# A change to a kernel

A Trainium2 kernel in raw Bass. Each change is traced through the code before it is run; then its result is given, and at the end why.

## The inputs

From the reference program:

~~~python
D_MODEL = 1024
BATCH = 1
SEQ = 1024
DEPTH = 2
DEC_BATCH = 8
DEC_SEQ = 8
PAST_LEN = 1024
PAGE_SIZE = 128
HEAD_DIM = 64
N_EVEN = (DEPTH + 1) // 2
N_ODD = DEPTH // 2
NSA_HEADS = 8
NSA_KV = 2
NSA_REP = NSA_HEADS // NSA_KV
CMP_STRIDE = 16
CMP_BLOCK = 2 * CMP_STRIDE
CMP_HIDDEN = 2 * HEAD_DIM
SEL_BLOCK = 64
N_SELECT = 16
WINDOW = 512
Q_BLOCK = 128
ROPE_DIM = HEAD_DIM // 4
ROPE_THETA = 500000.0
RWKV_HEADS = 8
RWKV_WIDTH = RWKV_HEADS * HEAD_DIM
LORA_W = 64
LORA_A = 64
LORA_G = 128
RWKV_GN_EPS = 64e-5
GLA_HEADS = 4
GLA_DK = D_MODEL // 2 // GLA_HEADS
GLA_DV = D_MODEL // GLA_HEADS
GLA_RANK = 16
GLA_TAU = 16.0
GLA_CHUNK = 64
D_FF = ((8 * D_MODEL // 3 + 255) // 256) * 256
NSA_Q = NSA_HEADS * HEAD_DIM
NSA_KVW = 3 * 2 * NSA_KV * HEAD_DIM
NSA_IN = NSA_Q + NSA_KVW + 3 * NSA_HEADS
RWKV_IN = 3 * RWKV_WIDTH + LORA_W + LORA_A + LORA_G
EVEN_IN = NSA_IN + RWKV_IN
MIX_WIDTH = NSA_Q + RWKV_WIDTH
GLA_KW = GLA_HEADS * GLA_DK
GLA_VW = GLA_HEADS * GLA_DV
~~~

The reference program's inputs, by name, type and shape:

~~~text
x_prompt: float32 [1, 1024, 1024]
x_sample: float32 [8, 8, 1024]
cache_nsa_kv: float32 [1, 80, 128, 4, 2, 64]
cache_nsa_win: float32 [1, 8, 512, 2, 2, 64]
state_rwkv: float32 [1, 8, 8, 64, 64]
state_rwkv_shift: float32 [1, 8, 1792]
state_gla: float32 [1, 8, 4, 128, 256]
page_table: int32 [8, 8]
norm_mix: float32 [2, 1024]
norm_ffn: float32 [2, 1024]
w_in_even: float32 [1, 1024, 3096]
nsa_qnorm: float32 [1, 64]
nsa_knorm: float32 [1, 3, 64]
cmp_w1: float32 [1, 2, 32, 64, 128]
cmp_w2: float32 [1, 2, 128, 64]
cmp_pe: float32 [1, 2, 32, 64]
rwkv_mu: float32 [1, 1792]
rwkv_w0: float32 [1, 512]
rwkv_wB: float32 [1, 64, 512]
rwkv_a0: float32 [1, 512]
rwkv_aB: float32 [1, 64, 512]
rwkv_gB: float32 [1, 128, 512]
rwkv_kk: float32 [1, 512]
rwkv_ka: float32 [1, 512]
rwkv_rk: float32 [1, 8, 64]
rwkv_ln_w: float32 [1, 512]
rwkv_ln_b: float32 [1, 512]
w_out_even: float32 [1, 1024, 1024]
w_in_odd: float32 [1, 1024, 3088]
gla_gate_up: float32 [1, 16, 512]
gla_gate_b: float32 [1, 512]
gla_norm: float32 [1, 256]
w_out_odd: float32 [1, 1024, 1024]
ffn_gate: float32 [2, 1024, 2816]
ffn_up: float32 [2, 1024, 2816]
ffn_down: float32 [2, 2816, 1024]
~~~

## The kernel

This version passes the check below. Parts that the changes do not touch are left out, as marked.

~~~python
from contextlib import ExitStack
import numpy as np
import concourse.bass as bass
from concourse import mybir
F32 = mybir.dt.float32
F32R = mybir.dt.float32r
I32 = mybir.dt.int32
BF16 = mybir.dt.bfloat16
ALU = mybir.AluOpType
ACT = mybir.ActivationFunctionType
AX = mybir.AxisListType.X
ds = bass.ds
P = 128
D = 1024
KT = D // P
NP = 1024
NB, SS = 8, 8
NS = NB * SS
TOK = NP + NS
HD = 64
FF = 2816
FT = FF // P
PARTS = ((0, 5), (5, 5), (10, 4), (14, 4), (18, 4))
CH = ((0, 384), (384, 384), (768, 320))
NCMP = 63
NSEL = 17
NEG = -1e30
KSETS = 3
QK = 512 + KSETS * P
NSAW = QK + KSETS * P + 24
RT = 14
EPS = 1e-6
GN_EPS = 64e-5
def _constants():
    i = np.arange(P)
    t64, c64 = i[:, None] % 64, np.arange(64)[None, :]
    same8 = (t64 // 8) == (c64 // 8)
    parts = {
        "ident": np.eye(P),
        "ones": np.ones((P, P)),
        "upto": (c64 >= t64) * 1.0,
        "upto8": (c64 >= t64) * same8 * 1.0,
        "bcol": np.broadcast_to((np.arange(8)[:, None] == c64[0][None, :] // 8) * 1.0, (P, 8, 64)),
        "brow": (t64 // 8 == np.arange(8)[None, :]) * 1.0,
        "scan": np.broadcast_to(np.where(np.arange(TOK) < NP, np.arange(TOK) % 64, np.arange(TOK) % 8)[None, :] != 0, (P, TOK)) * 1.0,
        "blk": (i[:, None] // 64 == i[None, :] // 64) * 1.0,
        "causal": np.where(i[None, :] <= i[:, None], 0.0, NEG),
        "window": np.where(i[None, :] > i[:, None], 0.0, NEG),
        "cmpmask": np.where(16 * np.arange(NCMP)[None, None, :] + 31 <= (i[:, None] + 128 * np.arange(8)[None, :])[:, :, None], 0.0, NEG),
        "seen": (i[:, None] >= 31) * 1.0,
        "id2": (t64 == c64) * 1.0,
        "below": (c64 < t64) * 1.0,
        "above": (c64 > t64) * 1.0,
        "below8": (c64 < t64) * same8 * 1.0,
        "above8": (c64 > t64) * same8 * 1.0,
        "smask": np.where(np.arange(8)[None, :] <= i[:, None] % 8, 0.0, NEG),
        "swmask": np.where(np.arange(8)[None, :] > i[:, None] % 8, 0.0, NEG),
        "selmap": ((16 * i[:, None] <= 64 * np.arange(NSEL)[None, :] + 63) & (16 * i[:, None] + 31 >= 64 * np.arange(NSEL)[None, :]) & (i[:, None] < NCMP)) * 1.0,
        "samerow": ((i[:, None] // 32 == i[None, :] // 32) & (i[:, None] % 8 == i[None, :] % 8)) * 1.0,
        "blkid": np.broadcast_to(np.arange(NSEL)[None, :] * 1.0, (P, NSEL)),
    }
    half = 8
    inv = (np.float32(500000.0) ** (-np.arange(half, dtype=np.float32) / np.float32(half))).astype(np.float32)
    pos = np.concatenate([np.arange(NP), 1024 + np.arange(NS) % SS, np.zeros(64)]).astype(np.float32)
    ang = pos[:, None] * inv[None, :]
    rope = np.concatenate([np.cos(ang), np.sin(ang)], axis=1).reshape(9, P, 16).transpose(1, 0, 2)
    parts["rope"] = rope
    return {k: np.ascontiguousarray(v, dtype=np.float32) for k, v in parts.items()}
GLA_CONST = ("ident", "ones", "upto", "upto8", "bcol", "brow", "scan")
PARAMS = (("mix", 16), ("ffn", 16), ("mu", 14), ("w0", 4), ("a0", 4), ("kk", 4), ("ka", 4), ("rk", 4),
# ... lines 71 to 76 stand in the diff
        self.waited = {}
    def mark(self, instruction):
        instruction.then_inc(self.sem, 1)
    def next(self, engine, n=1):
        who = str(engine.engine)
        self.waited[who] = self.waited.get(who, 0) + n
        engine.wait_ge(self.sem, self.waited[who])
def signals(nc, ctx, prefix, listed):
    return names(**{n: Signal(nc, ctx, prefix + n) for n in listed.split()})
def allocate(nc, ctx):
    sb = lambda name, shape: ctx.enter_context(nc.sbuf_tensor(name, shape, F32))
    sem = lambda n: ctx.enter_context(nc.semaphore(n))
    param = sb("param", [P, sum(n for _, n in PARAMS)])
    col, at = {}, 0
    for name, n in PARAMS:
        col[name] = param[:, at:at + n]
        at += n
    with ExitStack() as whole:
        resid = whole.enter_context(nc.sbuf_tensor("resid", [P, KT, TOK], F32))
    low = ctx.enter_context(nc.sbuf_tensor("resid_low", [P, KT, TOK], F32R))
    g = names(nc=nc, param=param, col=col, resid=resid, resid_low=low, mean=sb("mean", [P, P]))
    g.next_sum = g.next_square = None
    g.norm_signals = signals(nc, ctx, "norm_", "squares squared mean_ready root_ready rounded lowered summed next_squared next_summed normed")
    g.split_signals = signals(nc, ctx, "split_", "high both early")
    g.const_here, g.tokens_moved = sem("const_here"), sem("tokens_moved")
    g.window_copied, g.resid_stored, g.resid_back = sem("window_copied"), sem("resid_stored"), sem("resid_back")
    g.acts_here = [sem(f"acts_here{i}") for i in range(KT)]
    g.x_here, g.param_here = [sem(f"x_here{c}") for c in range(3)], sem("param_here")
    g.ff_sems = names(**{n: sem("ff_" + n) for n in (
        "gate_here", "up_here", "down_here0", "down_here1", "gate_hi", "up_hi", "down_hi", "gate_lo", "up_lo", "down_lo",
        "gate_done", "up_done", "down_done", "silu_done", "gate_out", "up_out", "down_out", "hid_ready")})
    g.out_sems = names(**{n: sem("wo_" + n) for n in ("here0", "here1", "hi", "lo", "done", "out")})
    g.ps = ctx.enter_context(nc.psum_tensor("ps", [P, 8, 512], F32))
    return g
def allocate_mixer(g, ctx, shapes):
    sb = lambda name, shape: ctx.enter_context(g.nc.sbuf_tensor(name, shape, F32))
    layer = g.layer
    const = sb(f"const{layer}", [P, sum(int(np.prod(s[1:])) for s in shapes.values())])
    items, at = {}, 0
    for name, s in shapes.items():
        n = int(np.prod(s[1:]))
        v = const[:, at:at + n]
        items[name] = v.rearrange("p (a b) -> p a b", b=s[2]) if len(s) == 3 else v
        at += n
    with ExitStack() as whole:
        act = whole.enter_context(g.nc.sbuf_tensor(f"act{layer}", [P, KT, TOK], F32))
    act_high = None
    if layer == 0:
        ctx.enter_context(g.nc.sbuf_tensor("act_place", [P, KT, TOK], F32))
    else:
        act_high = ctx.enter_context(g.nc.sbuf_tensor("act_high", [P, KT, TOK], F32R))
    m = names(nc=g.nc, next_sum=g.next_sum, next_square=g.next_square, const=const, tokens_moved=g.tokens_moved, resid_low=g.resid_low, resid_stored=g.resid_stored, resid_back=g.resid_back, spilled=g.spilled, col=g.col, resid=g.resid, mean=g.mean, ps=g.ps, norm_signals=g.norm_signals,
              const_here=g.const_here, acts_here=g.acts_here, x_here=g.x_here, param_here=g.param_here, layer=layer, act=act, act_high=act_high, shapes=shapes, **items)
    return m
def load_inputs(g, d):
    nc = g.nc
    with nc.Block() as block:
        @block.sync
        def _(sp):
            for c, (o, n) in enumerate(CH):
                sp.dma_start(g.resid[:, :, o:o + n], d.x[:, :, o:o + n]).then_inc(g.x_here[c], 16)
                if c == 0:
                    sp.dma_start(g.param[:, :], d.param).then_inc(g.param_here, 16)
        @block.gpsimd
        def _(pool):
            pool.memset(g.mean[:, :], 1.0 / D)
def products(pe, g, bank, hi, lo, k, xh, xl, first, last):
    passes = ((hi, xh), (lo, xh), (hi, xl))
    for i, (w, x) in enumerate(passes):
        for c, (o, n) in enumerate(CH):
            mm = pe.matmul(g.ps[:, bank + c, 0:n], w[:, k, :], x[:, o:o + n],
# ... lines 148 to 474 left out
def nsa_project(g, d, rw, c):
# ... lines 476 to 482 left out
    with ExitStack() as ctx:
# ... lines 484 to 494 left out
        product, squared, summed, root, scaled = sem("product"), sem("squared"), sem("summed"), sem("root"), sem("scaled")
# ... lines 496 to 529 left out
        def _(pe):
            def project(t, R):
                b = 3 * (t % 2)
                if t >= 2:
                    pe.wait_ge(scaled, t - 1)
# ... lines 535 to 554 left out
            def turn(t, R):
# ... lines 556 to 558 left out
                for j in range(7):
                    mm = pe.transpose(g.ps[:, 6 + j // 4, (j % 4) * P:(j % 4) * P + R], qk[t % 2][0:R, j * P:j * P + P],
                                      g.ident[0:R, 0:R])
# ... lines 562 to 571 left out
        def _(act):
# ... lines 573 to 580 left out
            for t, R in tiles:
# ... lines 582 to 590 left out
                if t >= 1:
                    act.wait_ge(scaled, t)
# ... lines 593 to 600 left out
        def _(dve):
# ... lines 602 to 623 left out
            for t, R in tiles:
# ... lines 625 to 641 left out
                dve.tensor_tensor(v, v, rn[0:R, 0, :].unsqueeze(2).to_broadcast([R, H, HD]), ALU.mult).then_inc(scaled, 1)
# ... lines 643 to 677 left out
def nsa_compress(g, d, c):
    nc = g.nc
    with ExitStack() as ctx:
# ... lines 681 to 709 left out
        def _(pe):
# ... lines 711 to 718 left out
            def hidden(s):
# ... lines 720 to 728 left out
                if s == 0:
                    pe.wait_ge(rows_here, 16 * 16)
                    for x in range(4):
                        for i in range(4):
                            mm = pe.transpose(g.ps[:, 4 + x, i * P:(i + 1) * P], rows[:, i, x, :], g.ident)
# ... lines 734 to 841 left out
def nsa_prompt(g, d):
# ... lines 843 to 848 left out
        return len(keys(t, part)) + part
    steps = [(y, a, min(4, 2 * size(y) - a)) for y in range(len(pairs)) for a in range(0, 2 * size(y), 4)]
    of_pair = [[x for x, s in enumerate(steps) if s[0] == y] for y in range(len(pairs))]
    with ExitStack() as ctx:
        sem = lambda s: ctx.enter_context(nc.semaphore("na_" + s))
        sb = lambda s, shape, dt=F32: ctx.enter_context(nc.sbuf_tensor("na_" + s, shape, dt))
        idle = g.resid[:, :, :].rearrange("p a n -> p (a n)")
        prob = [idle[:, 0:2048].rearrange("p (a n) -> p a n", n=1024), idle[:, 2048:3584].rearrange("p (a n) -> p a n", n=768)]
        probT = [idle[:, 3584:5632].rearrange("p (s n) -> p s n", n=P), idle[:, 5632:7168].rearrange("p (s n) -> p s n", n=P)]
        top = sb("top", [P, 4, 2])
        total = sb("total", [P, 4, 2])
        weight = sb("weight", [P, 4, 2])
        masks = sb("masks", [P, 3, P], BF16)
        cmpmask = sb("cmpmask", [P, 8, NCMP], BF16)
        scored, maxed, expd, scaled = sem("scored"), sem("maxed"), sem("expd"), sem("scaled")
        turned, moved = sem("turned"), sem("moved")
        masks_ready, blank, summed, stored = sem("masks_ready"), sem("blank"), sem("summed"), sem("stored")
        block = ctx.enter_context(nc.Block())
        ident, causal, window = (masks[:, x, :] for x in range(3))
        @block.sync
        def _(sp):
            sp.dma_start(g.pt[:, :], d.pages).then_inc(g.pt_here, 16)
            sp.wait_ge(g.pt_here, 16)
            for b in range(4):
                load_past(g, d, sp, b)
            sp.dma_start(g.newv[:, :, 0:2 * P], d.kv[NP:TOK, 512:768].rearrange("(b q) c -> q b c", q=SS)).then_inc(g.small_here, 16)
            sp.dma_start(d.gate_rows, g.gates[0:NS, 8, :]).then_inc(g.gates_out, 16)
            sp.wait_ge(g.gates_out, 16)
            for i in range(4):
                for b2 in range(2):
                    for h in range(8):
                        r0 = 64 * b2 + 8 * h
                        sp.dma_start(g.gate[r0:r0 + 8, i, :], d.gate_rows[(2 * i + b2) * 8:(2 * i + b2) * 8 + 8, 3 * h:3 * h + 3])\
                          .then_inc(g.small_here, 16)
            for b in range(4):
                sp.wait_ge(g.past_here[b], 9 * 16)
            sp.wait_ge(g.small_here, 65 * 16)
        @block.gpsimd
        def _(pool):
            for x in range(2):
                pool.memset(prob[1][:, x, 640 + NCMP:768], 0.0).then_inc(blank, 1)
        @block.tensor
        def _(pe):
            def scores(y):
                t, r, part = pairs[y]
                if y >= 1:
                    pe.wait_ge(expd, 2 * y)
                ks = keys(t, part)
                lo, n = ks[0] * P, len(ks) * P
                over = {len(ks) - 1: causal}
                if part == 1 and t >= 4:
                    over[0] = window
                f = [slice(64 * gr, 64 * gr + 64) for gr in range(2)]
                q = [g.qT[f[gr], r, t * P:t * P + P] for gr in range(2)]
                for a in range(0, n, 512):
                    m = min(512, n - a)
                    inside = [j for j in over if a <= j * P < a + m]
                    for gr in range(2):
                        mm = pe.matmul(g.ps[:, 2 * gr + a // 512, 0:m], q[gr], g.kT[f[gr], 1 + part, lo + a:lo + a + m], start=True, stop=not inside)
                for a in range(0, n, 512):
                    inside = [j for j in over if a <= j * P < a + min(512, n - a)]
                    for j in inside:
                        for gr in range(2):
                            mm = pe.matmul(g.ps[:, 2 * gr + a // 512, j * P - a:j * P - a + P], ident, over[j], start=False, stop=(j == inside[-1]))
                if part == 1:
                    out = [g.ps[:, 2 * gr + 1, 256:256 + NCMP] for gr in range(2)]
                    for gr in range(2):
                        pe.matmul(out[gr], q[gr], g.kcT[f[gr], 8, :], start=True, stop=False, skip_group_check=True)
                    for gr in range(2):
                        mm = pe.matmul(out[gr], ident, cmpmask[:, t, :], start=False, stop=True, skip_group_check=True)
                mm.then_inc(scored, 1)
            def turn(x):
# ... lines 921 to 929 stand in the diff
                    mm = pe.transpose(g.ps[:, 4 + x % 2, (j - a) * P:(j - a) * P + P], prob[part][:, gr, at:at + P], g.ident)
                mm.then_inc(turned, 1)
            def values(y):
                t, r, part = pairs[y]
                n = size(y)
                pe.wait_ge(moved, of_pair[y][-1] + 1)
                if r == 0 and part == 0 and t >= 2:
                    pe.wait_ge(stored, t - 1)
                for s in range(n):
                    for gr in range(2):
                        if part == 1 and s == n - 1:
                            v = g.vc[:, 8, gr, :]
                        else:
                            v = g.vtok[:, keys(t, part)[s], (1 + part) * P + 64 * gr:(1 + part) * P + 64 * gr + 64]
# ... lines 944 to 949 stand in the diff
                if y + 1 < len(pairs):
                    scores(y + 1)
                xs = of_pair[y]
                for x in xs[0:2]:
                    turn(x)
                if y >= 1:
                    values(y - 1)
                for x in xs[2:]:
                    turn(x)
            values(len(pairs) - 1)
        @block.scalar
        def _(act):
            def exponent(y, gr):
                t, r, part = pairs[y]
                i = 2 * y + gr
                n = len(keys(t, part)) * P
                b = 2 * gr
                act.wait_ge(maxed, i + 1)
                if y >= 2:
                    act.wait_ge(turned, of_pair[y - 2][-1] + 1)
                x = prob[part][:, gr, :]
                s = g.ps[:, b:b + 2, :].rearrange("p a n -> p (a n)")[:, 0:n]
                a = act.activation(x[:, 0:n], s, ACT.Exp, bias=top[:, i % 4, 0:1], accum_out=total[:, i % 4, 0:1])
                if part == 1:
                    a = act.activation(x[:, 640:640 + NCMP], g.ps[:, b + 1, 256:256 + NCMP], ACT.Exp, bias=top[:, i % 4, 1:2],
                                       accum_out=total[:, i % 4, 1:2])
                a.then_inc(expd, 1)
            def move(x):
                y, a, n = steps[x]
                part = pairs[y][2]
                act.wait_ge(turned, x + 1)
                if y >= 2:
                    act.wait_ge(summed, y - 1)
                act.activation(probT[part][:, a:a + n, :], g.ps[:, 4 + x % 2, 0:n * P].rearrange("p (a b) -> p a b", b=P), ACT.Copy)\
                   .then_inc(moved, 1)
            act.wait_ge(blank, 2)
            exponent(0, 0)
            exponent(0, 1)
            for y in range(len(pairs)):
                xs = of_pair[y]
                for gr in range(2):
                    for x in xs[gr:gr + 1]:
                        move(x)
                    if y + 1 < len(pairs):
                        exponent(y + 1, gr)
                for x in xs[2:]:
                    move(x)
        @block.vector
        def _(dve):
            def maxima(y, gr):
                t, r, part = pairs[y]
                i = 2 * y + gr
                n = len(keys(t, part)) * P
                b = 2 * gr
                dve.wait_ge(scored, y + 1)
                if y >= 2:
                    dve.wait_ge(expd, i - 3)
                s = g.ps[:, b:b + 2, :].rearrange("p a n -> p (a n)")[:, 0:n]
                m = dve.tensor_reduce(top[:, i % 4, 0:1], s, AX, ALU.max, negate=True)
                if part == 1:
                    m = dve.tensor_reduce(top[:, i % 4, 1:2], g.ps[:, b + 1, 256:256 + NCMP], AX, ALU.max, negate=True)
                m.then_inc(maxed, 1)
            def weights(y, gr):
                t, r, part = pairs[y]
                i = 2 * y + gr
                dve.wait_ge(expd, i + 1)
                gate = lambda c: g.gates[:, t, 3 * (4 * gr + r) + c:3 * (4 * gr + r) + c + 1]
                n = len(keys(t, part)) * P
                dve.reciprocal(weight[:, i % 4, 0:1 + part], total[:, i % 4, 0:1 + part])
                dve.drain()
                x = prob[part][:, gr, :]
                m = dve.tensor_scalar(x[:, 0:n], x[:, 0:n], weight[:, i % 4, 0:1], gate(1 + part), ALU.mult, ALU.mult)
# ... lines 1022 to 1024 left out
                m.then_inc(scaled, 1)
# ... lines 1026 to 1032 left out
            dve.tensor_copy(ident, g.ident)
# ... lines 1034 to 1050 left out
def nsa_sample(g, d):
    nc = g.nc
    with ExitStack() as ctx:
# ... lines 1054 to 1086 left out
        def _(pe):
# ... lines 1088 to 1111 left out
            def turn_compressed(i):
                pe.wait_ge(cmp_norm, i + 1)
                pe.transpose(g.ps[0:NCMP, 3, 256:256 + P], prob[:, 1536 + 16:1536 + 16 + NCMP], g.ident).then_inc(cmp_turned, 1)
# ... lines 1115 to 1120 left out
            def turn(i):
                pe.wait_ge(expd, i + 1)
                for a in range(14):
                    if a < 12:
                        mm = pe.transpose(g.ps[:, 4 + a // 4, (a % 4) * P:(a % 4) * P + P], prob[:, a * P:a * P + P], g.ident)
                    else:
                        c = 1536 + 8 * (a - 12)
                        mm = pe.transpose(g.ps[0:8, 7, (a - 12) * P:(a - 12) * P + P], prob[:, c:c + 8], g.ident)
# ... lines 1129 to 1147 left out
            def turn_output(i):
# ... lines 1149 to 1151 left out
                pe.transpose(g.ps[0:64, 7, 256:256 + P], o[:, :], g.ident).then_inc(o_turned, 1)
# ... lines 1153 to 1288 left out
def rwkv_mix(g, d, late):
    nc = g.nc
    with ExitStack() as ctx:
        sb = lambda s, shape: ctx.enter_context(nc.sbuf_tensor("rw_" + s, shape, F32))
        kept = lambda s, shape: late.enter_context(nc.sbuf_tensor("rw_" + s, shape, F32, side="right"))
        two = lambda s, shape: [sb(f"{s}{i}", shape) for i in range(2)]
        idle = g.resid[:, :, :]
# ... lines 1296 to 1301 left out
        b = names(
# ... lines 1303 to 1308 left out
            ar=[ar0[:, :, :, :], idle[:, 0:2, :].rearrange("p a (c x t) -> p (a c x t)", x=1, t=64).rearrange("p (c x t) -> p c x t", x=2, t=64)],
            spare=[ar0[:, :, :, :].rearrange("p c x t -> p (c x t)")[:, 0:TOK], idle[:, 0, :]],
            raw=[sb("raw", [P, TOK])[:, :], idle[:, 2, :]],
            v=[sb("v", [P, TOK])[:, :], idle[:, 3, :]],
            bt=[sb("bt", [P, TOK])[:, :], idle[:, 4, :]],
            kt=[sb("kt", [P, TOK])[:, :], idle[:, 5, :]],
            bonus=[sb("bonus", [P, TOK])[:, :], idle[:, 6, :]],
            y=[sb("y", [P, TOK])[:, :], idle[:, 7, :]],
# ... lines 1317 to 1323 left out
        h = signals(nc, ctx, "rh_", "scored masked tokens powers wg_ready wg_out u_ready u_out y_ready y_out s_ready s_out m8_s "
                    "lowered mixed squared rooted logged summed decayed factored spared bonus_in centered scaled shifted")
# ... lines 1326 to 1328 left out
        taken = [ctx.enter_context(nc.semaphore(f"rw_taken{i}")) for i in range(2)]
        rwkv_features(g, d, b, s, w_here, small, st_here, sq, rs)
        rwkv_heads(g, d, b, h, w_here, st_here, stored, y_stored, filled, taken)
        g.finished = range(s.product.sem.num, taken[1].num + 1)
# ... lines 1333 to 1526 left out
def rwkv_heads(g, d, b, s, w_here, st_here, stored, y_stored, filled, taken):
    nc = g.nc
    halves = [slice(0, 64), slice(64, P)]
    BANK = (2, 4)
# ... lines 1531 to 1544 left out
    place, count = {}, [0, 0]
    for j in range(4):
        for name, x in fills(j):
            place[j, name] = (x, count[x])
            count[x] += 1
    bank = lambda j, name: BANK[place[j, name][0]]
    mixed, squared, rooted, logged, summed, decayed = s.mixed, s.squared, s.rooted, s.logged, s.summed, s.decayed
    factored, spared, bonus_in, centered, scaled, shifted = s.factored, s.spared, s.bonus_in, s.centered, s.scaled, s.shifted
    def full(eng, j, name):
        x, n = place[j, name]
        eng.wait_ge(filled[x], n + 1)
    def free(eng, j, name):
        x, n = place[j, name]
        if n:
            eng.wait_ge(taken[x], n)
    def consumed(eng, j, name):
        x, n = place[j, name]
        eng.wait_ge(taken[x], n + 1)
    def fill_done(j, name, instruction):
        instruction.then_inc(filled[place[j, name][0]], 1)
    def took(j, name, instruction):
        instruction.then_inc(taken[place[j, name][0]], 1)
# ... lines 1567 to 1572 left out
    with nc.Block() as block:
# ... lines 1574 to 1603 left out
        def _(pe):
            def scores(j, i):
# ... lines 1606 to 1609 left out
                for c in range(n):
                    t = slice(64 * (c0 + c), 64 * (c0 + c) + 64)
                    art = ar[:, c0 + c, :, :].rearrange("p a t -> p (a t)")
                    for x, left in enumerate((bt, kt)):
                        for h in halves:
                            o = 256 * (c % 2) + P * x
                            pe.matmul(g.ps[h, c // 2, o:o + P], left[h, t], art[h, :], start=True, stop=True)
                    for h in halves:
                        pe.matmul(g.ps[h, 6, 64 * c:64 * c + 64], art[h, 0:64], bt[h, t], start=True, stop=True)
                for q in reversed(range(0, n, 2)):
                    m = min(2, n - q)
                    t = slice(64 * (c0 + q), 64 * (c0 + q + m))
                    if m == 2:
                        both = ar[:, c0 + q:c0 + q + 2, :, :].rearrange("p c a t -> p (c a t)")[:, 64:192]
                        pe.transpose(g.ps[:, 3 + q, 0:P], both, g.ident)
                    pe.transpose(g.ps[0:64, 3 + q, 0:P], ar[:, c0 + q, 0, :], g.ident)
                    for x, src in enumerate((bt, kt, v)):
                        mm = pe.transpose(g.ps[0:64 * m, 3 + q, P * x + P:P * x + 2 * P], src[:, t], g.ident)
# ... lines 1628 to 1652 left out
                    for c, f, to in tiles:
                        mm = pe.matmul(g.ps[to, c % 2, at + 64:at + P], b.lowi[f, c, :], up_[f, c, 1, :] if level else g.id2[f, :], start=True, stop=True)
                    if level < last:
                        for c, f, to in tiles:
                            mm = pe.matmul(g.ps[to, 5 + c % 2, at // 2:at // 2 + 64], up_[f, c, 0, :], b.low[f, c, :], start=True, stop=True)
                (s.wg_ready if level == 6 else s.powers).mark(mm)
            def through(j, i, c):
                up_, wg, st = b.up[ring(j, i)], b.wg[ring(j, i)], b.st[j % 2]
                if (j, i, c) != (0, 0, 0):
                    s.s_out.next(pe)
                    if c == 0:
                        s.y_out.next(pe)
                if i == 4:
                    s.wg_out.next(pe)
                    pe.wait_ge(st_here, 16 * (j + 1))
                pu = g.ps[:, 7, 0:64]
                for h in halves:
                    pe.matmul(pu[h, :], up_[h, c, 1, :], wg[h, c, 1, :], start=True, stop=False)
                if i == 4:
                    for q in range(NB):
                        for h in halves:
                            mm = pe.matmul(pu[h, :], b.m8[h, 0, q, :], b.st8[h, q, :], start=False, stop=(q == NB - 1))
                else:
                    for h in halves:
                        mm = pe.matmul(pu[h, :], wg[h, c, 0, :], st[h, :], start=False, stop=True)
                s.u_ready.mark(mm)
            def update(j, i, c):
                c0 = RWKV_GROUPS[i][0]
                tok, tri = b.tok[ring(j, i)], b.tri[ring(j, i)]
                s.u_out.next(pe)
                if i == 4:
                    pe.wait_ge(taken[0], sum(x == 0 for k in range(j + 1) for name, x in fills(k) if "bonus" not in name or k < j))
                if i == 4:
                    for q in range(NB):
                        ps = g.ps[:, BANK[0], 64 * q:64 * q + 64]
                        for h in halves:
                            pe.matmul(ps[h, :], b.m8[h, 2, q, :], b.u[h, :], start=True, stop=False)
                        for h in halves:
                            pe.matmul(ps[h, :], b.m8[h, 1, q, :], tok[h, c, 3, :], start=False, stop=False)
                        for h in halves:
                            mm = pe.matmul(ps[h, :], g.id2[h, :], b.st8[h, q, :], start=False, stop=True)
                else:
                    ps = g.ps[:, 7, 64:P]
                    for h in halves:
                        pe.matmul(ps[h, :], tok[h, c, 1, :], b.u[h, :], start=True, stop=False)
                    for h in halves:
                        mm = pe.matmul(ps[h, :], tok[h, c, 2, :], tok[h, c, 3, :], start=False, stop=True)
                s.s_ready.mark(mm)
                if i == 4:
                    s.m8_s.next(pe)
                py = g.ps[:, 7, 256 + 64 * c:256 + 64 * c + 64]
                for h in halves:
                    pe.matmul(py[h, :], b.u[h, :], tri[h, c, 1, :], start=True, stop=False)
                for h in halves:
                    pe.matmul(py[h, :], tok[h, c, 3, :], tri[h, c, 3, :], start=False, stop=False)
                if i == 4:
                    for q in range(NB):
                        for h in halves:
                            mm = pe.matmul(py[h, :], b.st8[h, q, :], b.m8[h, 1, q, :], start=False, stop=(q == NB - 1))
                else:
                    for h in halves:
                        mm = pe.matmul(py[h, :], b.st[j % 2][h, :], b.ar[j % 2][h, c0 + c, 1, :], start=False, stop=True)
                s.y_ready.mark(mm)
            def project(j, what, c, k0, k1):
                n = 5 + 3 * j + "krv".index(what)
                name = f"{what}{c}"
                o, m = CH[c]
                if k0 == 0:
                    if c == 0:
                        pe.wait_ge(w_here[n % 2], 16 * (n // 2 + 1))
                    free(pe, j, name)
                for k in range(k0, k1):
                    mm = pe.matmul(g.ps[:, bank(j, name), 0:m], b.w[n % 2][:, k, :], g.act[:, k, o:o + m], start=(k == 0), stop=(k == KT - 1))
                if k1 == KT:
                    fill_done(j, name, mm)
            def single(j, name, left, right):
                c = int(name[-1])
                o, m = CH[c]
                free(pe, j, name)
                fill_done(j, name, pe.matmul(g.ps[:, bank(j, name), 0:m], left, right[:, o:o + m], start=True, stop=True))
            def decay(j, name, of):
                h = slice(0, 64) if "z" in name else slice(64, P)
                single(j, name, b.lw[h, 0, P * of:P * of + P], b.lora[h, 0, :])
            def mean(j, c):
                single(j, f"mean{c}", g.blk, b.y[(j - 1) % 2])
            def var(j, c):
                if c == 0:
                    centered.next(pe)
                single(j, f"var{c}", g.blk, b.bt[(j - 1) % 2])
            def gate(j, c):
                single(j, f"gate{c}", b.lw[:, 1, P * (j - 1):P * j], b.lora[:, 1, :])
            def length(j, c):
                if c == 0:
                    squared.next(pe)
                single(j, f"kk{c}", g.blk, b.e[:, :])
            def bonus(j, c):
                if c == 0:
                    bonus_in.next(pe)
                    pe.wait_ge(s.s_out.sem, 17 * (j + 1))
                single(j, f"bonus{c}", g.blk, b.r[:, :])
            def early(j, c):
# ... lines 1754 to 1768 stand in the diff
                    project(j, "k", 0, 3, 6)
                if x == 2:
                    project(j, "k", 0, 6, 8)
                    early(j, 0)
                if x == 3:
                    early(j, 1)
                    project(j, "k", 1, 0, 2)
                if x == 4:
                    early(j, 2)
                    project(j, "k", 1, 2, 4)
                if x == 5:
                    project(j, "k", 1, 4, 7)
                if x == 6:
                    project(j, "k", 1, 7, 8)
                    project(j, "k", 2, 0, 2)
                if x == 7:
                    project(j, "k", 2, 2, 5)
                if x == 8:
                    project(j, "k", 2, 5, 8)
                if x == 9:
                    project(j, "r", 0, 0, 2)
                    later(j, 0)
                if x == 10:
                    project(j, "r", 0, 2, 4)
                    later(j, 1)
                if x == 11:
                    project(j, "r", 0, 4, 6)
                    later(j, 2)
                if x == 12:
                    project(j, "r", 0, 6, 8)
                    project(j, "r", 1, 0, 1)
                if x == 13:
                    project(j, "r", 1, 1, 4)
                if x == 14:
                    project(j, "r", 1, 4, 7)
                if x == 15:
                    project(j, "r", 1, 7, 8)
                    length(j, 0)
                if x == 16:
                    length(j, 1)
                    project(j, "r", 2, 0, 2)
                if x == 17:
                    length(j, 2)
                    project(j, "r", 2, 2, 4)
                if x == 18:
                    project(j, "r", 2, 4, 7)
                if x == 19:
                    project(j, "r", 2, 7, 8)
                    project(j, "v", 0, 0, 2)
                if x == 20:
                    project(j, "v", 0, 2, 5)
                if x == 21:
                    project(j, "v", 0, 5, 8)
                if x == 22:
                    project(j, "v", 1, 0, 3)
                if x == 23:
                    project(j, "v", 1, 3, 6)
                if x == 24:
                    project(j, "v", 1, 6, 8)
                if 24 <= x <= 26 and j >= 1:
                    gate(j, x - 24)
                if x == 25:
                    project(j, "v", 2, 0, 2)
                if x == 26:
                    project(j, "v", 2, 2, 4)
                if x == 27:
                    project(j, "v", 2, 4, 7)
                if x == 28:
                    project(j, "v", 2, 7, 8)
                if 29 <= x <= 31 and j < 2:
                    for name in (("nz0", "nz1"), ("nz2", "na0"), ("na1", "na2"))[x - 29]:
                        decay(j, name, j + 2)
                if x == 34:
                    bonus(j, 0)
                    bonus(j, 1)
                if x == 35:
                    bonus(j, 2)
# ... lines 1846 to 1851 stand in the diff
                    s.wg_out.next(pe)
                    scores(j, i + 1)
                    for c in range(4):
                        through(j, i, c)
                        if c == 0:
                            beside(j, 8 * i)
                        inverse(j, i + 1, 2 * c)
                        if c >= 1:
                            beside(j, 8 * i + 2 * c)
                        update(j, i, c)
                        inverse(j, i + 1, 2 * c + 1)
                        beside(j, 8 * i + 2 * c + 1)
                else:
                    through(j, 4, 0)
# ... lines 1866 to 1872 stand in the diff
                            beside(j, 33 + level)
            s.s_out.next(pe)
            s.y_out.next(pe)
        @block.scalar
        def _(act):
            def tokens(j, i):
                n = size(i)
                s.scored.next(act)
                for q in reversed(range(0, n, 2)):
                    turned = g.ps[:, 3 + q, :].rearrange("p (x h t) -> p h x t", x=4, h=2)
                    for p in range(min(2, n - q)):
                        for h in range(2):
                            a = act.activation(b.tok[ring(j, i)][halves[h], q + p, :, :], turned[halves[p], h, :, :], ACT.Copy)
                    s.tokens.mark(a)
            def outputs(j, i):
                c0, n = RWKV_GROUPS[i]
                s.s_out.next(act, n)
                if i == 0 and j >= 2:
                    act.wait_ge(y_stored, 16 * (j - 1))
                s.y_out.mark(act.activation(b.y[j % 2][:, 64 * c0:64 * (c0 + n)], g.ps[:, 7, 256:256 + 64 * n], ACT.Copy))
            def raw(j, what, c):
                n = 3 * j + "krv".index(what)
                name = f"{what}{c}"
                o, m = CH[c]
                full(act, j, name)
                if c == 0 and n >= 2:
                    act.wait_ge(mixed.sem, n - 1)
                took(j, name, act.activation(b.raw[n % 2][:, o:o + m], g.ps[:, bank(j, name), 0:m], ACT.Copy))
            def sigmoid(j, name, of):
                c = int(name[-1])
                o, m = CH[c]
                z = "z" in name
                full(act, j, name)
                a = act.activation((b.lw_ if z else b.a)[:, o:o + m], g.ps[:, bank(j, name), 0:m], ACT.Sigmoid, bias=g.col["w0" if z else "a0"][:, of:of + 1])
                took(j, name, a)
            def logs():
                act.drain()
                logged.mark(act.activation(b.lw_[:, :], b.lw_[:, :], ACT.Copy, scale=-float(np.exp(-0.5))))
            def decay(j, x):
                if x == 0:
                    summed.next(act)
                    a = act.activation(b.lw_[:, :], b.lw_[:, :], ACT.Exp)
                if x == 1:
                    a = act.activation(b.kt[j % 2], b.cum[:, :], ACT.Exp, scale=-1.0)
                if x == 2:
                    act.drain()
                    a = act.activation(b.cum[:, :], b.cum[:, :], ACT.Exp)
                decayed.mark(a)
            def beside(j, x):
                q = j - 1
                if 10 <= x <= 12 and j >= 1:
                    c = x - 10
                    o, m = CH[c]
                    full(act, j, f"var{c}")
                    took(j, f"var{c}", act.activation(b.bt[q % 2][:, o:o + m], g.ps[:, bank(j, f"var{c}"), 0:m], ACT.Sqrt,
                                                      bias=g.col["gneps"], scale=1.0 / HD))
                if x == 17 and j >= 1:
                    scaled.next(act)
                    shifted.mark(act.activation(b.y[q % 2], b.y[q % 2], ACT.Identity, bias=g.col["lnb"][:, q:q + 1], scale=g.col["lnw"][:, q:q + 1]))
                if j == 3:
                    return
                if j == 0:
                    if 3 <= x <= 5:
                        sigmoid(0, f"z{x - 3}", 1)
                    if x == 6:
                        logs()
                    if x == 9:
                        decay(1, 0)
                    if 10 <= x <= 12:
                        sigmoid(0, f"a{x - 10}", 1)
                    if 13 <= x <= 14:
# ... lines 1944 to 2004 left out
        def _(dve):
            def masks(j, i):
# ... lines 2007 to 2051 left out
            def update(j, i, c):
# ... lines 2053 to 2055 left out
                if i == 4:
                    s.m8_s.mark(dve.tensor_tensor(b.m8[:, 1, :, :], b.ar[j % 2][:, 16, 1, :].unsqueeze(1).to_broadcast([P, NB, 64]), g.bcol, ALU.mult))
                    s.y_ready.next(dve)
                    m = dve.tensor_tensor(b.st8[:, :, :], g.ps[:, BANK[0], :].rearrange("p (q t) -> p q t", t=64),
# ... lines 2060 to 2083 left out
            def beside(j, x):
# ... lines 2085 to 2087 left out
                if j >= 1:
# ... lines 2089 to 2104 left out
                    if x == 16:
                        dve.drain()
                        scaled.mark(dve.tensor_tensor(y, y, bt, ALU.mult))
# ... lines 2108 to 2177 left out
            masks(0, 0)
            for level in range(7):
                inverse(0, 0, level)
            for j, i in order:
                after = follows(j, i)
                if i < 4:
                    masks(j, i + 1)
# ... lines 2185 to 2191 left out
                else:
                    beside(j, 32)
                    through(j, 4, 0)
                    if after:
                        masks(*after)
# ... lines 2197 to 2204 left out
def gla_mix(g, d, const_size):
    nc = g.nc
    with ExitStack() as ctx:
# ... lines 2208 to 2211 left out
        with ExitStack() as first:
            first.enter_context(nc.sbuf_tensor("gl_norm_before", [P, const_size - here_size + 2 * TOK + 16], F32))
# ... lines 2214 to 2230 left out
        t = signals(nc, ctx, "gl_", "soft shifted exped keys outer o_ready o_out state kt8_ready qe8_ready rooted scaled drafted rounded")
# ... lines 2232 to 2234 left out
def gla_heads(g, d, b, s, signal, here, first_here, small, st_here, st_stored, st8_stored, o_stored, rs):
# ... lines 2236 to 2238 left out
    soft, shifted, exped, keys, rooted, scaled = signal.soft, signal.shifted, signal.exped, signal.keys, signal.rooted, signal.scaled
# ... lines 2240 to 2250 left out
    place, order = {}, []
    taken = [0, 0]
    for h in phases:
        for x in sequence(h):
            if x[0] != "S":
                taken[by_vector(x)] += 1
                place[h, x] = (len(order), taken[by_vector(x)])
                order.append((h, x))
    def bank(h, x):
        return g.ps[:, 4 + place[h, x][0] % 4, :]
    def full(eng, h, x):
        eng.wait_ge(s.filled, place[h, x][0] + 1)
    def consumed(eng, h, x):
        eng.wait_ge(s.taken_d if by_vector(x) else s.taken_a, place[h, x][1])
    def free(eng, h, x):
        n = place[h, x][0]
# ... lines 2267 to 2291 left out
    def used(eng, u):
# ... lines 2293 to 2296 left out
        elif name[0] in "KQ":
            full(eng, n - 1, name[0] + "2")
        elif name[0] in "AB":
# ... lines 2300 to 2309 left out
    with nc.Block() as block:
# ... lines 2311 to 2369 left out
        def _(pe):
# ... lines 2371 to 2415 left out
            def step(h, t):
# ... lines 2417 to 2419 left out
                if t < 8:
                    if t >= 1:
                        state.next(pe, 2)
                    elif h >= 1:
# ... lines 2424 to 2446 left out
            for h in phases:
                n, q = h + 1, h - 1
                for x in sequence(h):
# ... lines 2450 to 2454 left out
                    if kind == "N":
                        raw = b.raw[q % 2]
                        pe.wait_ge(scaled.sem, 3 * q + (3 if t == 4 else 1 + t % 2))
                        free(pe, h, x)
                        if t < 4:
                            for r in range(4):
                                mm = pe.transpose(out[:, r * P:r * P + P], raw[:, 4 * (t % 2) + r, P * (t // 2):P * (t // 2) + P], g.ident)
                        else:
                            for y in range(2):
                                mm = pe.transpose(out[:, NS * y:NS * y + NS], raw[0:NS, 8, P * y:P * y + P], g.ident[0:NS, 0:NS])
# ... lines 2465 to 2481 left out
                    if kind == "F":
# ... lines 2483 to 2491 left out
                        done(pe.transpose(out[0:R, P:2 * P], b.kd[:, t * P:t * P + R], g.ident))
        @block.scalar
        def _(act):
# ... lines 2495 to 2503 left out
            def roots(q):
                act.drain()
                if q >= 1:
                    act.wait_ge(scaled.sem, 3 * q)
# ... lines 2508 to 2586 left out
        def _(dve):
# ... lines 2588 to 2609 left out
            def scale(q):
# ... lines 2611 to 2615 left out
                for y in range(2):
                    part = raw[:, 4 * y:4 * y + 4, :]
                    scaled.mark(dve.tensor_tensor(part, part, b.root[:, 4 * y:4 * y + 4].unsqueeze(2).to_broadcast([P, 4, 256]), ALU.mult))
                scaled.mark(dve.tensor_scalar(raw[0:NS, 8, :], raw[0:NS, 8, :], b.root[0:NS, 8:9], None, ALU.mult))
# ... lines 2620 to 2821 left out
~~~

## The check

Each version is built for the chip and then run in the instruction-level simulator with its race detector on. The run must end, and the outputs must be finite and agree with the reference within bounds. A version can fail by a data race, a semaphore race, a deadlock, NaN or inf, wrong values, a read of memory that it has not written, or a refusal by the build. The simulator fills memory that was never written with NaN and refuses most reads of bytes that still belong to an earlier tile.

## Change 1, to the kernel above

~~~diff
--- before.py
+++ after.py
@@ -71,6 +71,9 @@
           ("lnw", 4), ("lnb", 4), ("gb", 4), ("gn", 2), ("eps", 1), ("gneps", 1))
 def names(**items):
     return type("Names", (), items)()
+def constant_products(pe, out, left, right, n):
+    for _ in range(n):
+        pe.matmul(out, left, right, start=True, stop=True)
 class Signal:
     def __init__(self, nc, ctx, name):
         self.sem = ctx.enter_context(nc.semaphore(name))
@@ -921,9 +924,11 @@
                 y, a, n = steps[x]
                 t, r, part = pairs[y]
                 m = size(y)
-                pe.wait_ge(scaled, 2 * y + (a + n - 1) // m + 1)
                 if x >= 2:
                     pe.wait_ge(moved, x - 1)
+                if t < 4:
+                    constant_products(pe, g.ps[:, 4 + x % 2, 0:3 * P], ident, masks[:, :, :].rearrange("p a n -> p (a n)"), 1)
+                pe.wait_ge(scaled, 2 * y + (a + n - 1) // m + 1)
                 for j in range(a, a + n):
                     gr, s = divmod(j, m)
                     at = 640 if part == 1 and s == m - 1 else s * P
@@ -944,6 +949,7 @@
                         mm = pe.matmul(g.ps[64 * gr:64 * gr + 64, 6 + t % 2, r * P:r * P + P], v, probT[part][:, gr * n + s, :],
                                        start=(part == 0 and s == 0), stop=(part == 1 and s == n - 1))
                 mm.then_inc(summed, 1)
+            constant_products(pe, g.ps[:, 7, 0:P], g.ident, g.ident, 8)
             pe.wait_ge(masks_ready, 1)
             scores(0)
             for y in range(len(pairs)):
@@ -1754,15 +1760,21 @@
                 decay(j, f"z{c}", 1) if j == 0 else mean(j, c)
             def later(j, c):
                 decay(j, f"a{c}", 1) if j == 0 else var(j, c)
+            def idle(n):
+                constant_products(pe, g.ps[:, BANK[1], 384:512], g.ident, g.ident, n)
             def beside(j, x):
                 if j == 3:
                     if 2 <= x <= 4:
                         early(j, x - 2)
-                    if 9 <= x <= 11:
+                    elif 9 <= x <= 11:
                         later(j, x - 9)
-                    if 24 <= x <= 26:
+                    elif 24 <= x <= 26:
                         gate(j, x - 24)
+                    else:
+                        idle(2)
                     return
+                if x in (32, 33) or x >= 36:
+                    idle(3 if x == 32 else 2)
                 if x == 0:
                     project(j, "k", 0, 0, 3)
                 if x == 1:
@@ -1846,6 +1858,7 @@
             scores(0, 0)
             for level in range(7):
                 inverse(0, 0, level)
+                idle(2)
             for j, i in order:
                 after = follows(j, i)
                 if i < 4:
@@ -1866,7 +1879,9 @@
                     beside(j, 32)
                     if after:
                         scores(*after)
+                    idle(2)
                     update(j, 4, 0)
+                    idle(2)
                     if after:
                         for level in range(7):
                             inverse(*after, level)
~~~

### Trace

1. The hunks, in order.
- Hunk 1 adds `constant_products`: n matmuls into `out`, each `start=True, stop=True`, with no wait and no increment.
- Hunk 2, `turn(x)` of `nsa_prompt`: the `scaled` wait moves below the `moved` wait; for `t < 4` one bf16 matmul `ident` by `masks` goes to bank `4 + x % 2`, columns 0:384.
- Hunk 3: eight fp32 matmuls `g.ident` by `g.ident` into bank 7, columns 0:128, above `pe.wait_ge(masks_ready, 1)`.
- Hunk 4, `rwkv_heads`: `idle(n)` writes bank `BANK[1]` = 4, columns 384:512; `beside` calls it for j = 3 and for x = 32, 33 and x ≥ 36.
- Hunk 5: `idle(2)` after each `inverse(0, 0, level)`.
- Hunk 6: `idle(2)` before and after `update(j, 4, 0)`.

2. Legality. Hunk 2: stationary [128,128] bf16, moving [128,384] bf16, output 384 fp32 columns = 1536 bytes, inside one bank. Hunks 3 to 6: 128 columns; for hunks 4 to 6, bank 4 bytes 1536 to 2048. No new SBUF, no new semaphore; increments are untouched.

3. Hunk 2, the moved wait. The transposes still follow both waits, with the same values. Swapping two waits on one queue changes no condition for the instructions behind them and forms no cycle.

4. Hunk 2, the write. Does `move` still read the bank? `move(x)` reads `g.ps[:, 4 + x % 2, 0:n * P]` and increments `moved`. At x = 2 the wait is `moved >= 1`, so `move(0)` has finished with bank 4; at x = 7, `moved >= 6` covers `move(5)` on bank 5. At x = 0 and 1 no `move` has touched the banks. The Trainium skill, "PSUM — Partial Sum Buffer", states that matmuls start and complete in program order, so the transposes land after the filler, and `move` reads only their n·128 columns. `masks` is read after `masks_ready`, which precedes `scores(0)`; that this one increment covers all three slices is decided in lines 1034 to 1050, left out, though `scores(0)` reads `ident` and `causal` and later ones `window` under no further wait.

5. Hunk 3. Bank 7 serves `values` for odd t: `g.ps[64 * gr:64 * gr + 64, 6 + t % 2, r * P:r * P + P]` with `start=(part == 0 and s == 0)`. The first use, t = 1, r = 0, restarts columns 0:128 after the filler in PE order. `g.ident` belongs to the mixer constants and `nsa_project` and `nsa_compress` read it in earlier blocks. No other engine reads bank 7 before `summed`. Closed by the `start` flag.

6. Hunk 4, who else uses bank 4. Two users are printed. Fills placed on `BANK[1]` write `0:m` with m ≤ 384 and are read as `g.ps[:, bank(j, name), 0:m]`. `scores` writes `g.ps[:, 3 + q, ...]` for `q in reversed(range(0, n, 2))`: with n = 4, q = 2 and 0, so banks 5 and 3; bank 6 and banks `c // 2` = 0, 1 besides. `inverse` prints banks `c % 2` and `5 + c % 2`. `through` and `update` use bank 7 and `BANK[0]` = 2. So bank 4 carries fills only, and bytes 1536 to 2048 are read by nobody.

7. Can `idle` fall inside an open group on bank 4? The same page warns that a `first_mm` matmul clears the written-bits of the whole bank on its quadrants, so a later non-start matmul overwrites. For j < 3, `idle` runs at x = 32, 33, ≥ 36 and around `update(j, 4, 0)`. The last projection `project(j, "v", 2, 7, 8)` closes at x = 28; the first opens at x = 0. `decay`, `bonus` go through `single`, start and stop in one. For j = 3 only `single` fills run (mean, var, gate). Hunk 5 precedes every `beside`. Lines 1754 onward show x = 0 of the next j after the i = 4 branch. No group is cut; values are unchanged.

8. Can `idle` write bank 4 while another engine reads it? The page's rule is bank × quadrant, not address: a PE write and a ScalarE or VectorE read of disjoint columns of one bank collide. Every fill waits `free(pe, j, name)`, that is `taken[x] >= n`, before writing. `idle` has no such wait.
- j = 3: `early(3, c)` at x = 2, 3, 4 fills `mean0..2`. PE calls for i = 0: `beside(3, 0)`, 1, 2, 3, 4, 5, 6, 7. At x = 5 comes `idle(2)`, after `update(3, 0, 2)` and `inverse`.
- `later` at x = 9, 10, 11 fills `var0..2`; ScalarE reads them at its x = 10, 11, 12 with `full(act, j, f"var{c}")` then `took`. PE runs `idle(2)` at x = 8, 12, 13.
- `gate` at x = 24..26, `idle` at x = 27 onward.
Each fill is consumed one slot after it is made, so `var2` is read at ScalarE's x = 12, beside PE's `idle` at x = 12.

9. Does another wait order them? Between `var2` (x = 11, end of c = 1, i = 1) and `idle` at x = 12, PE runs `through(3, 1, 2)`, waiting `s_out`, and `inverse` at level 4. ScalarE's read of `var2` follows `full` alone and precedes nothing that PE waits on, unless `inverse` waits on a ScalarE instruction queued after `beside(3, 12)`; the slot numbering puts that read level with the `idle`, not before it. So the race exists if `var2` sits on bank 4. `fills(j)`, lines 1531 to 1544, is left out, so the bank of each name is not printed. Two banks with `count[x]` and `taken[x]` suggest either alternation or one bank per consuming engine; in `update`, `taken[0]` guards bank 2 over all fills with x = 0 except `bonus`.

10. j < 3, x = 32 and after. Fills `na1`, `na2` are made at x = 31 and `idle(3)` runs at x = 32; `bonus0`, `bonus1` at x = 34, `bonus2` at x = 35, `idle(2)` at x = 36. With `beside(j, 33 + level)`, only one `inverse` lies between x = 35 and 36. A wait on an `inverse` result covers the consumer's earlier queue entries only if the consumer reads the fill before that result; the VectorE and ScalarE orders, lines 1944 to 2004 and most of 2108 to 2204, are left out. Two fills in one slot, as `na1` and `na2`, point to both banks in use just before `idle(3)`, with only `through(j, 4, 0)` between; its waits are `s_out`, `y_out`, `wg_out`, `st_here`, none a `taken[1]`.

11. A counter-check on step 8. The printed code lets `py` in bank 7 be written at columns 256 onward while `s_ready` releases a reader of columns 64:128 of the same bank, for i < 4 with no wait between `s.s_ready.mark(mm)` and the next matmul. The passing version holds this pattern. This shows that a PE write beside a read of disjoint columns in one bank goes through the check, provided the VectorE `update` for i < 4 waits on `s_ready` only; for i = 4 it adds `s.y_ready.next(dve)`, and lines 2053 to 2055 are left out, so it may wait for `y_ready` there too. How the detector grades PSUM overlap, the Trainium skill does not say.

12. Weighing. Steps 2 to 7 close: no illegal operand, no cut group, no cycle, no unwritten read. The open item is `idle` into bank 4 with no `taken[1]` wait, beside reads of columns 0:384 by ScalarE or VectorE. The bytes are disjoint, but the hardware rule is by bank, the check names bank conflicts as races, every other PE writer of that bank waits in `free`, and `idle` runs in some forty slots next to fills. The counter-example of step 11 rests on unprinted lines. The forecast is a PSUM bank conflict on bank 4, first likely at x = 32 of j = 0 after `na1`, `na2`; a pass remains well possible.

Verdict before the run: it fails with a data race (chance of passing: 42 in 100).

### Result

The version failed with a data race.

~~~text
PsumBankConflict: PSUM bank conflict (core 0): PE WRITE(ps) and the earlier Activation READ(ps) both use PSUM bank 4, partitions 0-31, and nothing orders them: the earlier instruction is Activation instruction #123 and engine PE is only synchronized with Activation instructions through #121.
Prior Instruction I-5753 : ACT Activation wait:S[rw_filled1]>=14 out=[dt.float32@rw_a_set+768:[[1088, 128], [1, 320]]] in=[dt.float32@ps_set+2048:[[4096, 128], [1, 320]], dt.float32@param_set+52:[[82, 128], [1, 1]], 1, 0] func=ActivationFunctionType.Sigmoid  update:S[rw_taken1]++1
Current Instruction I-1727 :  PE Matmult out=[dt.float32@ps_set+2432:[[4096, 128], [1, 128]]] in=[dt.float32@const0_set:[[3523, 128], [1, 128]], dt.float32@const0_set:[[3523, 128], [1, 128]]] start_tensor_calc=True stop_tensor_calc=True tile_size=(128, 128) tile_position=(0, 0) 
~~~

## Trying a fix

Step 10 found it. Activation #123, waiting `rw_filled1` >= 14, reads 320 columns of bank 4; the PE write at ps_set+2432 is `idle`, synchronized only through #121. `idle` is to get a wait for `taken[1]` at the count of fills issued there, and a place before the `bonus` fills.

~~~diff
--- before.py
+++ after.py
@@ -1567,5 +1567,7 @@
         x, n = place[j, name]
         eng.wait_ge(taken[x], n + 1)
+    issued = [0, 0]
     def fill_done(j, name, instruction):
+        issued[place[j, name][0]] += 1
         instruction.then_inc(filled[place[j, name][0]], 1)
     def took(j, name, instruction):
@@ -1762,4 +1764,6 @@
                 decay(j, f"a{c}", 1) if j == 0 else var(j, c)
             def idle(n):
+                if issued[1]:
+                    pe.wait_ge(taken[1], issued[1])
                 constant_products(pe, g.ps[:, BANK[1], 384:512], g.ident, g.ident, n)
             def beside(j, x):
@@ -1774,6 +1778,6 @@
                         idle(2)
                     return
-                if x in (32, 33) or x >= 36:
-                    idle(3 if x == 32 else 2)
+                if 32 <= x <= 34:
+                    idle((3, 2, 8)[x - 32])
                 if x == 0:
                     project(j, "k", 0, 0, 3)
~~~

Every `idle` now follows the reads of all fills issued on bank 4, at j = 3 too. The eight products of x = 36 to 39 move to x = 34, before the `bonus` fills, whose readers may need later PE work. The risk is a deadlock: an unprinted reader, of `mean2`, `var2` or `gate2`, could stand behind PE work that follows the wait. `free` already waits one slot after a fill, which makes a pass likely. Chance of passing: 77 in 100.

The patched version passed the check.

The pass bears out the missing `taken[1]` wait; the patched version was not run on a chip. It cures the fault. The wait holds filler until every issued bank 4 fill has been read, and slots 36 to 39 lose their filler to x = 34. That `bonus` readers "may need later PE work" was a guess at left-out lines. The reader of `var2` is not unprinted, as the try has it: it stands in ScalarE's `beside` at x = 12; only the readers of `mean2` and `gate2` are left out. That `free` waits "one slot after a fill" rests on `fills(j)`, which is left out: `free` waits for the bank's previous fill, however many slots back that was. No run tested the move alone, nor hunks 2 and 3 alone.

## Why change 1 failed

The rule is exclusion by PSUM bank × quadrant, not by address. The Trainium skill, "PSUM — Partial Sum Buffer", states it.

Before the change, each fill of this bank was protected by `free`, which waits until the bank's previous fill has been read.

A chip would be harmed when the two overlap: the skill page reports `PSUM_COLLISION` and wrong read data even on disjoint columns.

The trace in hindsight. Steps 8 and 10 decided it: `idle` has no `taken[1]` wait, and `idle(3)` follows `na1`, `na2`. Step 12 named the likely first place, x = 32 of j = 0.

Step 9 is false in "all fills with x = 0 except `bonus`": the sum drops only the `bonus` fills of the current j and counts those with `k < j`. Step 6 is false in "Two users are printed": by its own count `scores` writes banks 3 and 5, so the fills are the only printed user of bank 4 before the change.

The first result settles that `na2` sits on bank 4, that no other wait covers its read, and step 11's doubt: disjoint columns of one bank conflict. The bank of `var2` stays open. Step 12's "the check names bank conflicts as races" is not in the printed check; only the message and its result show that one counts as a data race.

The patched version shows that the `taken[1]` waits, at j = 3 too, form no deadlock. With no filler left at x = 36 to 39, it does not show whether a wait there could be met.

Steps 4, 5, 6, 9, 10 and 11 rested on left-out lines; step 8's "consumed one slot after" is printed only for `var`, `z` and `a`.

To carry over. When filler matmuls are aimed at unused columns of a PSUM bank that ScalarE or VectorE also reads, check that each one is ordered after every earlier access by those engines in its bank and quadrants, and before every later one. The release semaphore of the bank's real fills does the first part, and so does any other wait that covers those accesses; disjoint columns in one bank and quadrant give no protection.
